# A change to a kernel

A Trainium2 kernel in Tile. Each change is traced through the code before it is run; then its result is given, and at the end why.

## The inputs

From the reference program:

~~~python
D_MODEL = 1024
BATCH = 1
SEQ = 1024
DEPTH = 1
N_META = 16
BLOCK = 128
HEAD_DIM = 64
ROPE_THETA = 10000.0
EPS = 1e-6
NEG_INF = -1e30
SA_HEADS = 8
SA_KV_HEADS = 1
TOPK_MAX = 256
IDX_HEADS = 4
IDX_DIM = 64
SW_HEADS = 8
SW_KV_HEADS = 2
WINDOW = 128
D_FF = 2816
IN_SIZES = (
    SA_HEADS * HEAD_DIM,
    SA_KV_HEADS * HEAD_DIM,
    SA_KV_HEADS * HEAD_DIM,
    IDX_HEADS * IDX_DIM,
    IDX_DIM,
    IDX_HEADS,
    SW_HEADS * HEAD_DIM,
    SW_KV_HEADS * HEAD_DIM,
    SW_KV_HEADS * HEAD_DIM,
    D_MODEL,
    D_MODEL,
)
IN_WIDTH = int(sum(IN_SIZES))
IN_SPLITS = tuple(int(v) for v in np.cumsum(IN_SIZES)[:-1])
kernel_name = "hybrid_dsa_swa_sink_macaron_meta"
_drawn_inputs = setup_inputs
def setup_inputs(seed: int = 0) -> dict:
    key = jax.random.key(seed)
    ks = jax.random.split(key, 20)
    f32 = jnp.float32
    nrm = lambda k, shape, fan_in: jax.random.normal(k, shape, f32) * (fan_in ** -0.5)
    gain = lambda k, shape: 1.0 + 0.01 * jax.random.normal(k, shape, f32)
    L = DEPTH
    return {
        "x": jax.random.normal(ks[0], (BATCH, SEQ, D_MODEL), f32),
        "meta_tokens": jax.random.normal(ks[1], (N_META, D_MODEL), f32),
        "norm_ffn1": gain(ks[2], (L, D_MODEL)),
        "w_ffn1_gate": nrm(ks[3], (L, D_MODEL, D_FF), D_MODEL),
        "w_ffn1_up": nrm(ks[4], (L, D_MODEL, D_FF), D_MODEL),
        "w_ffn1_down": nrm(ks[5], (L, D_FF, D_MODEL), D_FF),
        "norm_mix": gain(ks[6], (L, D_MODEL)),
        "w_in": nrm(ks[7], (L, D_MODEL, IN_WIDTH), D_MODEL),
        "sinks": 0.5 * jax.random.normal(ks[8], (L, SW_HEADS), f32),
        "w_branch_sparse": nrm(ks[9], (L, SA_HEADS * HEAD_DIM, D_MODEL), SA_HEADS * HEAD_DIM),
        "w_branch_swa": nrm(ks[10], (L, SW_HEADS * HEAD_DIM, D_MODEL), SW_HEADS * HEAD_DIM),
        "w_out": nrm(ks[11], (L, D_MODEL, D_MODEL), D_MODEL),
        "norm_ffn2": gain(ks[12], (L, D_MODEL)),
        "w_ffn2_gate": nrm(ks[13], (L, D_MODEL, D_FF), D_MODEL),
        "w_ffn2_up": nrm(ks[14], (L, D_MODEL, D_FF), D_MODEL),
        "w_ffn2_down": nrm(ks[15], (L, D_FF, D_MODEL), D_FF),
        "norm_final": gain(ks[16], (D_MODEL,)),
    }
def setup_inputs(seed=0):
    import zlib
    import numpy as np
    out = dict(_drawn_inputs(seed))
    spreads = {}
    factors = {'norm_ffn1': 8.0, 'norm_mix': 8.0, 'sinks': 8.0, 'norm_ffn2': 8.0, 'norm_final': 5.712}
    for name, (base, spread) in spreads.items():
        noise = np.random.default_rng([zlib.crc32(name.encode()), seed]).standard_normal(out[name].shape)
        drawn = base * np.exp(spread * noise) if base else spread * noise
        out[name] = __import__('jax').numpy.asarray(drawn.astype(out[name].dtype))
    for name, factor in factors.items():
        out[name] = (out[name] * factor).astype(out[name].dtype)
    return out
~~~

## The kernel

This version passes the check below. Parts that the changes do not touch are left out, as marked.

~~~python
from contextlib import ExitStack
import numpy as np
import concourse.bass as bass
import concourse.tile as tile
from concourse import mybir
from concourse._compat import with_exitstack
F16 = mybir.dt.float16
F32 = mybir.dt.float32
I32 = mybir.dt.int32
U16 = mybir.dt.uint16
AF = mybir.ActivationFunctionType
ALU = mybir.AluOpType
P = 128
D = 1024
KD = D // P
SEQ = 1024
META = 16
T = META + SEQ
DFF = 2816
NF = DFF // P
NB = SEQ // P
HD = 64
TOPK = 256
ORDERED = {mybir.EngineType.PE, mybir.EngineType.DVE, mybir.EngineType.Activation, mybir.EngineType.Pool}
NEG = -1e30
MARK = -3e38
EPS = 1e-6
WS = 256.0
HS = 0.25
HW = (528, 512)
HS0 = (0, 528, 1040)
SUB_ALL = (((0, 272), (272, 528)), ((0, 512),))
SUB_TOK = (((0, 512),), ((0, 512),))
F_GROUPS = ((0, 6), (6, 12), (12, 18), (18, 22))
def blocks_of(subs):
    out = []
    for c0, c1 in subs:
        if (c1 - c0) % P:
            out.append((c0, c0 + META))
            c0 += META
        while c0 < c1:
            out.append((c0, c0 + P))
            c0 += P
    return out
@with_exitstack
def layer_kernel(ctx: ExitStack, tc: tile.TileContext, xT, gains, wgu1, wd1, win, wvi, wbs, wbw, wout,
                 wgu2, wd2, sinks, rope, m_swa0, m_swa, m_sp0, eye, out):
    nc = tc.nc
    cst = ctx.enter_context(tc.tile_pool(name="cst", bufs=1))
    big = ctx.enter_context(tc.tile_pool(name="big", bufs=1))
    dram = ctx.enter_context(tc.tile_pool(name="dram", bufs=1, space=bass.MemoryType.DRAM))
    ph = {}
    def open_phase(name):
        ph["stack"] = ExitStack()
        ph["sb"] = ph["stack"].enter_context(tc.tile_pool(name="sb" + name, bufs=1))
        ph["ps"] = ph["stack"].enter_context(
            tc.tile_pool(name="ps" + name, bufs=1, space=bass.MemoryType.PSUM))
        ph["mix"] = name == "mix"
    def close_phase():
        ph["stack"].close()
    def hp(shape, dt, name):
        return big.tile(shape, dt, tag="hp", name=name, bufs=36)
    def ntmp(name):
        return big.tile([P, 528], F32, tag="nt", name=name, bufs=2)
    def tmp(shape, dt, name):
        return ph["sb"].tile(shape, dt, tag="t", name=name, bufs=6)
    def atmp(shape, dt, name):
        return ph["sb"].tile(shape, dt, tag="ta", name=name, bufs=2)
    def mcst(shape, dt, name, bufs=1):
        return ph["sb"].tile(shape, dt, tag=name, name=name, bufs=bufs)
    def mmps(name):
        return ph["ps"].tile([P, 512], F32, tag="mm", name=name, bufs=3)
    def qkps(name):
        return ph["ps"].tile([P, 512], F32, tag="qk", name=name, bufs=2)
    def trps(name):
        if not ph["mix"]:
            return ph["ps"].tile([P, ph["S"], 512], F32, tag="w", name=name, bufs=8 // ph["S"])[:, 0, :]
        return ph["ps"].tile([P, 512], F32, tag="tr", name=name, bufs=2)
    def small(w, name):
        pool = cst if name.startswith("n_") else ph["sb"]
        return pool.tile([P, w], F32, tag=name, name=name, bufs=2)
    def ptile(name):
        return ph["sb"].tile([P, T], F32, tag="P", name=name, bufs=3)
    open_phase("ffn1")
    ph["S"] = 2
    h = [[hp([P, HW[x]], F32, "h") for _ in range(KD)] for x in range(2)]
    def load_h(x):
        for k in range(KD):
            nc.sync.dma_start(h[x][k], xT[k][:, HS0[x]:HS0[x + 1]])
    load_h(0)
    ident = cst.tile([P, P], F32, name="ident")
    nc.sync.dma_start(ident, eye)
    g_all = cst.tile([P, 4, KD], F32, name="g_all")
    nc.sync.dma_start(g_all, gains)
    ones = cst.tile([P, 1], F32, name="ones")
    nc.vector.memset(ones, 1.0)
    def load_raw(src, n):
        st = big.tile([P, 1024], F32, tag="wst", name="wst", bufs=2)
        nc.sync.dma_start(st[:, :n], src)
        return st
    def split_w(sp, st, n):
        nc.scalar.activation(sp[:, 0, :n], st[:, :n], AF.Copy, scale=WS)
        nc.vector.scalar_tensor_tensor(sp[:, 1, :n], st[:, :n], WS, sp[:, 0, :n],
                                       op0=ALU.mult, op1=ALU.subtract)
    def wsp_tile():
        return big.tile([P, 2, 1024], F16, tag="wsp", name="wsp", bufs=4)
    def load_w(src, n, st=None):
        if st is None:
            st = load_raw(src, n)
        sp = wsp_tile()
        split_w(sp, st, n)
        return sp
    def mm3(ps, w, wcols, xt, xcols, start, stop):
        nc.tensor.matmul(ps, w[:, 0, wcols], xt[:, 0, xcols], start=start, stop=False)
        nc.tensor.matmul(ps, w[:, 0, wcols], xt[:, 1, xcols], start=False, stop=False)
        nc.tensor.matmul(ps, w[:, 1, wcols], xt[:, 0, xcols], start=False, stop=stop)
    def proj(ps, w, u, c0, c1):
        nk = len(u)
        for k in range(nk):
            mm3(ps, w, slice(k * P, (k + 1) * P), u[k], slice(c0, c1), k == 0, k == nk - 1)
    def square_into(k, hk, acc):
        w = hk.shape[1]
        if k == 0:
            nc.scalar.activation(acc[:, :w], hk, AF.Square)
        else:
            sq = ntmp("sq")
            nc.scalar.activation(sq[:, :w], hk, AF.Square)
            nc.vector.tensor_add(acc[:, :w], acc[:, :w], sq[:, :w])
    def new_acc():
        return big.tile([P, 528], F32, tag="acc", name="acc", bufs=2)
    def norm_stats(acc, subs):
        bl = blocks_of(subs)
        nb = len(bl)
        ps = trps("nsum")
        for j, (b0, _) in enumerate(bl):
            nc.tensor.matmul(ps[:, j:j + 1], acc[:, b0:b0 + P], ones, start=True, stop=True)
        a = small(8, "n_a")
        nc.vector.tensor_scalar(a[:, :nb], ps[:, :nb], 1.0 / D, EPS, op0=ALU.mult, op1=ALU.add)
        r = small(8, "n_r")
        nc.scalar.activation(r[:, :nb], a[:, :nb], AF.Sqrt)
        nc.vector.reciprocal(r[:, :nb], r[:, :nb])
        e = small(8, "n_e")
        nc.vector.tensor_mul(e[:, :nb], r[:, :nb], r[:, :nb])
        nc.vector.tensor_mul(e[:, :nb], e[:, :nb], a[:, :nb])
        nc.vector.tensor_scalar(e[:, :nb], e[:, :nb], -0.5, 1.5, op0=ALU.mult, op1=ALU.add)
        nc.vector.tensor_mul(r[:, :nb], r[:, :nb], e[:, :nb])
        return r
    def norm_bcast(r, subs):
        bl = blocks_of(subs)
        res = []
        for s0, s1 in subs:
            ps = trps("nbc")
            for j, (b0, b1) in enumerate(bl):
                if s0 <= b0 < s1:
                    nc.tensor.matmul(ps[:, b0 - s0:b1 - s0], r[:, j:j + 1].to_broadcast([P, P]),
                                     ident[:, :b1 - b0], start=True, stop=True)
            res.append((s0, s1, ps))
        return res
    def fpage(shape, dt, name):
        return ph["sb"].tile(shape, dt, tag="fp", name=name, bufs=27)
    def ftmp(name):
        return ph["sb"].tile([P, 528], F32, tag="ft", name=name, bufs=6)
    def fbtmp(name):
        return ph["sb"].tile([P, 528], F32, tag="fb", name=name, bufs=5)
    def wide(name):
        return ph["ps"].tile([P, ph["S"], 512], F32, tag="w", name=name, bufs=8 // ph["S"])
    def norm_u(r, hs, gi, subs, keep=False, saved=None):
        width = hs[0].shape[1]
        u = [hp([P, 2, width], F16, "u") for _ in range(KD)]
        rb = hp([P, width], F32, "rb") if keep else None
        for s0, s1, ps in norm_bcast(r, subs):
            w = s1 - s0
            for k in (range(KD) if saved is None else (0, 4, 1, 5, 2, 6, 3, 7)):
                if saved is not None and k % 4 < 2:
                    t = saved[k] = ftmp("un")
                else:
                    t = ntmp("un")
                nc.vector.scalar_tensor_tensor(t[:, :w], hs[k][:, s0:s1], g_all[:, gi, k:k + 1], ps[:, :w],
                                               op0=ALU.mult, op1=ALU.mult)
                nc.scalar.activation(u[k][:, 0, s0:s1], t[:, :w], AF.Copy)
                nc.vector.tensor_sub(u[k][:, 1, s0:s1], t[:, :w], u[k][:, 0, s0:s1])
            if keep:
                nc.scalar.activation(rb[:, s0:s1], ps[:, :w], AF.Copy)
        return (u, rb) if keep else u
    def ffn(u, rb, hs, gi, wgu, wd, other_half, passes, saved):
        S = ph["S"]
        wa = hs[0][0].shape[1] // S
        wb = 512 // S
        va = lambda t: t[:, :S * wa].rearrange("p (s w) -> p s w", s=S)
        vb = lambda t: t[:, :512].rearrange("p (s w) -> p s w", s=S)
        def split_x(dst, src):
            nc.scalar.activation(dst[:, 0, :], src, AF.Copy)
            nc.vector.tensor_sub(dst[:, 1, :], src, dst[:, 0, :])
        def new_hid(x):
            made[0] += 1
            shape = [P, 2, hs[x][0].shape[1]]
            if made[0] <= 11:
                return fpage(shape, F16, "hid")
            if made[0] <= 19:
                return hp(shape, F16, "hid")
            return big.tile(shape, F16, tag="nt", name="hid", bufs=2)
        made = [0]
        def halves_of(x):
            if x == 0:
                return [(s, s * wa, (s + 1) * wa) for s in range(S)]
            return [(0, 0, 512)]
        def plain(ps, w, tiles, x):
            for s, c0, c1 in halves_of(x):
                proj(ps[:, s, :c1 - c0], w, tiles, c0, c1)
        def pview(ps, x):
            return ps[:, :, :wa] if x == 0 else ps[:, 0:1, :512]
        def tview(t, x):
            return va(t) if x == 0 else t[:, None, :512]
        t_blocks = []
        def plain_pair(f):
            ws = [load_w(wgu[2 * f + i], 1024, raws.pop(0) if raws else None) for i in range(4)]
            vals = [None] * 4
            for x in range(2):
                if x == 1:
                    weights[0] = wide_weights(*jobs[0][1:3])
                    fetch(1)
                    t_blocks.extend(make_t())
                for i in range(2):
                    pg = wide("pg")
                    plain(pg, ws[2 * i], u[x], x)
                    s = fbtmp("silu")
                    nc.scalar.activation(tview(s, x), pview(pg, x), AF.Silu, scale=1.0 / WS)
                    if (x, i) == (0, 1):
                        other_half()
                    pu = wide("pu")
                    plain(pu, ws[2 * i + 1], u[x], x)
                    nc.vector.scalar_tensor_tensor(tview(s, x), pview(pu, x), HS / WS, tview(s, x),
                                                   op0=ALU.mult, op1=ALU.mult)
                    vals[2 * i + x] = s
            return vals
        def combine(a1, b1, a2, b2, t1):
            nc.gpsimd.tensor_sub(vb(t1), vb(b1), va(a1)[:, :, :wb])
            nc.gpsimd.tensor_sub(vb(b1), vb(b2), vb(b1))
            nc.gpsimd.tensor_sub(va(a1)[:, :, :wb], vb(b2), vb(t1))
            nc.gpsimd.tensor_sub(va(a2), va(a2), va(a1))
            return t1, a1, b1, a2
        WT = (512, S * wa, 512, S * wa)
        def make_t():
            res = [[], [], [], []]
            def gained(t, x, k):
                n = hs[x][k].shape[1]
                nc.vector.scalar_tensor_tensor(t[:, :n], hs[x][k], g_all[:, gi, k:k + 1], rb[x],
                                               op0=ALU.mult, op1=ALU.mult)
                return t
# ... lines 250 to 258 left out
                for lst, t, n in zip(res, combine(*tiles, ftmp("t1")), WT):
# ... lines 260 to 263 left out
        def product(ps, w, off, tiles, stride, n, start, stop):
            nk = len(tiles)
            for k in range(nk):
                wc = slice(off + k * P, off + (k + 1) * P)
                for j, (a, y) in enumerate(((0, 0), (0, 1), (1, 0))):
                    for s in range(S):
                        nc.tensor.matmul(ps[:, s, :n], w[:, a, wc], tiles[k][:, y, s * stride:s * stride + n],
                                         start=start and k == 0 and j == 0, stop=stop and k == nk - 1 and j == 2,
                                         skip_group_check=True)
        def sums(s1, s2, s3, s4, a11, a12, a21, a22):
            nc.vector.tensor_add(s1, a21, a22)
            nc.vector.tensor_sub(s2, s1, a11)
            nc.vector.tensor_sub(s3, a11, a21)
            nc.vector.tensor_sub(s4, a12, s2)
        def parts_of(x1, x2, x3, x4, n):
            return (x1, 0), (x1, n), (x2, 0), (x2, n), (x3, 0), (x3, n), (x4, 0)
        def high(sp, st, n):
            nc.scalar.activation(sp[:, 0, :n], st[:, :n], AF.Copy, scale=WS)
        def low(sp, st, n):
            nc.vector.scalar_tensor_tensor(sp[:, 1, :n], st[:, :n], WS, sp[:, 0, :n],
                                           op0=ALU.mult, op1=ALU.subtract)
        def sum_tiles():
            return [ph["sb"].tile([P, 1024], F32, tag="wS", name=n_, bufs=2) for n_ in ("sa", "sb")]
        def late_tiles():
            return (ph["sb"].tile([P, 2, 1024], F16, tag="ws", name="x3", bufs=2),
                    ph["sb"].tile([P, 2, 512], F16, tag="w4", name="x4", bufs=2))
# ... lines 290 to 303 left out
        weights, fetched = {}, {}
        def fetch(i):
            if i < len(jobs):
                n = 2 * jobs[i][3]
                fetched[i] = [load_raw(src, n) for src in jobs[i][1:3]]
# ... lines 309 to 336 left out
        def pump(t):
            while todo and t > 0:
                cost, step = todo.pop(0)
                step()
                t -= cost
        def drain():
            pump(1e9)
        def fast(weights, blocks, order):
            a11, a12, s2, s3, s1, s4, a22 = weights
            b11, b21, b22, t1, t2, t3, t4 = blocks
            what = {"p1": ("pa", a11, b11, wa, wa, True), "p6": ("pb", s2, t2, wa, wa, True),
                    "p7": ("pc", s3, t3, wb, wb, True), "p5": ("pd", s1, t1, wb, wb, True),
                    "c11": ("pa", a12, b21, wa, wa, False), "p74": ("pc", a22, t4, wa, wa, False),
                    "p53": ("pd", s4, b22, wb, wb, False)}
            banks = {}
            share = sum(c for c, _ in todo) / len(order)
            for name in order:
                bank, w, tiles, stride, n, start = what[name]
                if bank not in banks:
                    banks[bank] = wide(bank)
                ps = banks[bank]
                product(ps, *w, tiles, stride, n, start, True)
                pump(share)
                yield name, ps[:, :, :n]
            drain()
        UP = ("p1", "p6", "p7", "p5", "c11", "p74", "p53")
        DOWN = ("p1", "p7", "p5", "p6", "c11", "p74", "p53")
        turn = [0]
        def joint(blocks, order):
            i = turn[0]
            turn[0] += 1
            own = prepare(i + 1)
            todo.extend(own[:7] + tail[:4] + own[7:10] + tail[4:] + own[10:])
            tail.clear()
            return fast(weights.pop(i), blocks, order)
        def half_products(m, blocks, first, done):
            make = fbtmp if m else ftmp
            for what, ps in joint(blocks, UP):
# ... lines 375 to 381 left out
                elif what == "p7":
                    c22 = make("c22")
                    nc.vector.tensor_add(vb(c22), ps, va(base)[:, :, :wb])
                elif what == "p5":
                    nc.vector.tensor_add(vb(c22), ps, vb(c22))
                    done(3, c22, vb(c22))
                elif what == "p74":
                    c21 = make("c21")
                    nc.vector.tensor_add(va(c21), ps, va(base))
                    done(2, c21, va(c21))
                else:
                    c12 = va(base)[:, :, :wb]
                    nc.vector.tensor_add(c12, ps, c12)
                    done(1, base, c12)
        def gate_part(blocks):
            gates = [None] * 4
            def first(ps):
                t = ftmp("g11")
                nc.scalar.activation(va(t), ps, AF.Silu, scale=1.0 / WS)
                gates[0] = (t, va(t))
            def done(i, t, v):
                if i == 1:
                    c = ftmp("g12")
                    nc.scalar.activation(vb(c), v, AF.Silu, scale=1.0 / WS)
                    gates[1] = (c, vb(c))
                else:
                    nc.scalar.activation(v, v, AF.Silu, scale=1.0 / WS)
                    gates[i] = (t, v)
            half_products(0, blocks, first, done)
            return gates
        def up_part(blocks, gates):
            def done(i, v):
                g = gates[i][1]
                nc.vector.scalar_tensor_tensor(g, v, HS / WS, g, op0=ALU.mult, op1=ALU.mult)
            half_products(1, blocks, lambda ps: done(0, ps), lambda i, t, v: done(i, v))
            return [g[0] for g in gates]
        def add_down(d, x, ps, w, src=None):
            hv = va(hs[0][d])[:, :, :w] if x == 0 else vb(hs[1][d])
            nc.vector.scalar_tensor_tensor(hv, ps, DS, hv, op0=ALU.mult, op1=ALU.add)
        DS = 0.5 / (HS * WS)
        def fast_down(d, blocks):
            for what, ps in joint(blocks, DOWN):
                if what == "p1":
                    base = fbtmp("base")
                    nc.scalar.activation(va(base), ps, AF.Copy, scale=DS)
                elif what == "p6":
                    nc.vector.scalar_tensor_tensor(va(base), ps, DS, va(base), op0=ALU.mult, op1=ALU.add)
                    nc.gpsimd.tensor_add(vb(hs[1][d + 1]), vb(hs[1][d + 1]), va(base)[:, :, :wb])
                else:
                    e, x, w = {"c11": (d, 0, wa), "p7": (d + 1, 1, wb), "p5": (d + 1, 1, wb),
                               "p74": (d + 1, 0, wa), "p53": (d, 1, wb)}[what]
                    add_down(e, x, ps, w)
                    if what == "p74":
                        nc.gpsimd.tensor_add(va(hs[0][e]), va(hs[0][e]), va(base))
                    elif what == "p53":
                        nc.gpsimd.tensor_add(vb(hs[1][e]), vb(hs[1][e]), va(base)[:, :, :wb])
        jobs = []
        for f0, f1 in F_GROUPS:
# ... lines 440 to 445 left out
            if f1 < NF:
                for d in range(0, KD, 2):
                    o = 2 * f0 * P
                    jobs.append(("d", wd[d // 2][:, o:o + 2 * n], wd[d // 2][:, o + 2 * n:o + 4 * n], n))
        def split_later(lst, t, x, when=None):
            dst = new_hid(x)
            lst.append(dst)
            n = dst.shape[2]
            when = todo if when is None else when
            when.append((0, lambda: nc.scalar.activation(dst[:, 0, :], t[:, :n], AF.Copy)))
            when.append((0.7, lambda: nc.vector.tensor_sub(dst[:, 1, :], t[:, :n], dst[:, 0, :])))
        vals = plain_pair(0)
        blocks = (u[0][:4], u[0][4:], u[1][4:]) + tuple(t_blocks)
        with tc.manual_schedule(engines=ORDERED):
            for f0, f1 in F_GROUPS:
                last = f1 == NF
                made[0] = 0
                hid = []
                down = [[] for _ in range(7)]
                for f in range(f0, f1, 2):
                    if f:
                        vals = up_part(blocks, gates)
                    for i, c in enumerate((vals[0], vals[2], vals[3])):
                        split_later(down[i], c, i // 2)
                    if last:
# ... lines 471 to 475 left out
                    else:
                        spare = (ftmp if f == 0 else fbtmp)("t1")
                        quads = vals
                        todo.append((0, lambda: combine(*quads, spare)))
                        for i, t in ((0, spare), (2, vals[1]), (1, vals[0]), (3, vals[2])):
                            split_later(down[3 + i], t, i % 2 ^ 1, tail)
                    if f < NF - 2:
                        gates = gate_part(blocks)
                if not last:
                    for d in range(0, KD, 2):
                        fast_down(d, down)
        ready = None
        for x, subs, done in passes:
            c0, c1 = subs[0][0], subs[-1][1]
            full = c1 - c0 == hs[x][0].shape[1]
            acc = new_acc()
            for d in range(KD):
                nd = (f1 - f0) * P
                w = load_w(wd[d // 2][:, 2 * f0 * P + d % 2 * nd:2 * f0 * P + (d % 2 + 1) * nd], nd)
# ... lines 495 to 501 left out
                nc.vector.scalar_tensor_tensor(hv, pv, DS, hv, op0=ALU.mult, op1=ALU.add)
                square_into(d, hs[x][d][:, c0:c1], acc[:, c0:])
                if d == 0:
                    warm = small(1, "n_warm")
                    nc.scalar.activation(warm, acc[:, c0:c0 + 1], AF.Sqrt)
                if ready and d == 0:
                    r = norm_stats(*ready[:2])
                if ready and d == 1:
                    ready[2](r)
            ready = acc, subs, done
        return acc
    u1, rb1 = [], []
    def ffn1_norm(x):
        acc = new_acc() if x == 0 else acc_b
        for k in range(KD if x == 0 else 0):
            square_into(k, h[x][k], acc)
        u, rb = norm_u(norm_stats(acc, SUB_ALL[x]), h[x], 0, SUB_ALL[x], keep=True, saved=saved1 if x else None)
        u1.append(u)
        rb1.append(rb)
    saved1 = {}
    raws = [load_raw(wgu1[i], 1024) for i in range(2)]
    load_h(1)
    ffn1_norm(0)
    acc_b = new_acc()
    for k in range(KD):
        sq = acc_b if k == 0 else ftmp("sq")
        nc.gpsimd.tensor_mul(sq[:, :512], h[1][k], h[1][k])
        if k:
            nc.gpsimd.tensor_add(acc_b[:, :512], acc_b[:, :512], sq[:, :512])
    u2 = []
    hsp = dram.tile([KD, P, T], F32, name="hspill")
    def mix_norm(x, r):
        u2.append(norm_u(r, h[x], 1, SUB_ALL[x]))
        for k in range(KD):
            nc.sync.dma_start(hsp[k][:, HS0[x]:HS0[x + 1]], h[x][k])
    acc = ffn(u1, rb1, h, 0, wgu1, wd1, lambda: ffn1_norm(1),
              ((0, SUB_ALL[0], lambda r: mix_norm(0, r)), (1, SUB_ALL[1], None)), saved1)
    close_phase()
    open_phase("mix")
    cos, sin = [], []
    for lst, i in ((cos, 0), (sin, 1)):
        for x in range(2):
            t = hp([P, HW[x]], F32, "cs")
            nc.sync.dma_start(t, rope[i][:, HS0[x]:HS0[x + 1]])
            lst.append(t)
    msk0 = mcst([P, META + P], F32, "msk0")
    nc.sync.dma_start(msk0, m_swa0)
    msk1 = mcst([P, 2 * P], F32, "msk1")
    nc.sync.dma_start(msk1, m_swa)
# ... lines 551 to 559 left out
        for c0, c1 in subs:
# ... lines 561 to 574 left out
    def stack_q(ys, qt):
        scr = dram.tile([2, 2, P, 512], F16, tag="qscr", name="qscr", bufs=3)
        for half in range(2):
            nc.sync.dma_start(scr[:, half].rearrange("l r t -> r l t"), ys[half][:, :, :512])
        rows = scr.rearrange("l h (p j) t -> (l h p) j t", j=4)
        for i in range(2):
            nc.sync.dma_start(qt[i], rows[:, 2 * i:2 * i + 2, :])
    def stack_k(ys, kts, w):
        scr = dram.tile([2, P, 2, w], F16, tag=f"kscr{w}", name="kscr")
        for half in range(2):
            nc.sync.dma_start(scr[half], ys[half][:, :, :w])
        rows = scr.rearrange("h (p j) l t -> (h p) j l t", j=4)
        for j in range(4):
            for dup in range(2):
                nc.sync.dma_start(kts[j][64 * dup:64 * dup + 64, :, :w], rows[:, j])
    def q_half(w1, w2, x):
        qt = [hp([P, 2, 512], F16, "q") for _ in range(2)]
        c0 = META if x == 0 else 0
        stack_q(rope_split(w1, w2, x, ((c0, c0 + 512),)), qt)
        return qt
    kt = [[hp([P, 2, HW[x]], F16, "k") for _ in range(4)] for x in range(2)]
    qi, qs, qa = [], [], []
    VW = 196
# ... lines 598 to 600 left out
    def k_half(x):
        w1, w2 = load_w(win[0], 1024), load_w(win[1], 1024)
        stack_k(rope_split(w1, w2, x, SUB_ALL[x]), kt[x], HW[x])
    def q_groups(xs, first, n):
        res = [[] for _ in xs]
        for g in range(n):
            w1 = load_w(win[first + 2 * g], 1024)
            w2 = load_w(win[first + 2 * g + 1], 1024)
            for lst, x in zip(res, xs):
                lst.append(q_half(w1, w2, x))
        return res
# ... lines 612 to 632 left out
    def by_drop(b):
        return P * (b + 1) + META - TOPK < TOPK
    def v_meta(col_of):
        vm = mcst([P, 2, 512], F16, "vm")
        nc.gpsimd.memset(vm, 0.0)
        for hh in range(8):
            o = col_of(hh)
            nc.sync.dma_start(vm[16 * hh:16 * hh + 16, :, 64 * hh:64 * hh + 64], vt[0:16, :, 0, o:o + 64])
        return vm
    def pieces(w):
        n = -(-w // 512)
        step = -(-w // (n * 16)) * 16
        return [(c, min(w, c + step)) for c in range(0, w, step)]
    def qk(ps, qs, hh, b, head, c0, c1):
        lhs = qs[b // 4][hh // 4][(hh % 4) // 2][:, hh % 2, (b % 4) * P:(b % 4 + 1) * P]
        for x in range(2):
            s0, s1 = max(c0, HS0[x]), min(c1, HS0[x + 1])
            if s0 < s1:
                for hl in range(2):
                    nc.tensor.matmul(ps[:, s0 - c0:s1 - c0], lhs, kt[x][head][:, hl, s0 - HS0[x]:s1 - HS0[x]],
                                     start=hl == 0, stop=hl == 1)
    KA, KI, KS = 0, 1, 2
    sc = {}
    def score(b):
        w = META + P * (b + 1)
        raw = ph["sb"].tile([P, w], F32, tag=f"sc{b}", name=f"sc{b}")
        view = raw[:, ::-1] if by_drop(b) else raw
        wq = wn if by_drop(b) else wi
        for c0, c1 in pieces(w):
# ... lines 662 to 675 left out
    def by_max(b):
        w = META + P * (b + 1)
        raw, view = sc[b]
        drop = by_drop(b)
        for r in range((w - TOPK if drop else TOPK) // 8):
            m8 = small(8, f"m8_{b}")
            nc.vector.max(m8, raw)
            nc.vector.match_replace(out=raw, in_to_replace=m8, in_values=raw, imm_value=MARK)
        nc.vector.tensor_scalar(raw, raw, -2e38, NEG, op0=ALU.is_lt if drop else ALU.is_gt, op1=ALU.mult)
        if w - TOPK < P:
            nc.vector.tensor_add(view[:, w - P:], view[:, w - P:], sp0[:, META:])
    def search(bs):
        n = len(bs)
        nm = f"s{bs[0]}"
        def st(name, dt=I32, bufs=1):
            return mcst([P, n], dt, nm + name, bufs)
# ... lines 692 to 694 left out
        def accept(bias):
            s = st("S", F32, 2)
            for j, b in enumerate(bs):
                w = META + P * (b + 1)
                junk = ph["sb"].tile([P, T], F16, tag="jk", name="jk", bufs=1)
                nc.scalar.activation(junk[:, :w], sc[b][0], AF.Sign, bias=bias[:, j:j + 1],
                                     accum_out=s[:, j:j + 1])
            d = st("d", bufs=2)
            nc.vector.tensor_tensor(out=d, in0=s, in1=thr, op=ALU.is_ge)
            return d
# ... lines 705 to 720 left out
        for j, b in enumerate(bs):
            w = META + P * (b + 1)
            junk = ph["sb"].tile([P, T], F16, tag="jk", name="jk", bufs=1)
# ... lines 724 to 726 left out
        half = key.bitcast(U16).rearrange("p (n t) -> p n t", t=2)
        low, carry = st("low", F32), st("car", F32)
        nc.vector.tensor_tensor(out=low, in0=half[:, :, 0], in1=cnt, op=ALU.add)
        nc.vector.tensor_scalar(carry, low, 65536.0, None, op0=ALU.is_ge)
# ... lines 731 to 735 left out
    def select(b, kth):
        w = META + P * (b + 1)
        raw = sc[b][0]
        gt = ph["sb"].tile([P, T], F16, tag="jk", name="gt", bufs=1)[:, :w]
        eq = ph["sb"].tile([P, T], F16, tag="eq", name="eq", bufs=1)[:, :w]
# ... lines 741 to 749 left out
        nc.vector.tensor_scalar(raw, eq, -1.0, -NEG, op0=ALU.add, op1=ALU.mult)
    def transposed(srcs, pt, base):
        for i in range(0, len(srcs), 4):
            part = srcs[i:i + 4]
            n = len(part) * P
            ps = trps("ptr")
            for j, s in enumerate(part):
                nc.tensor.transpose(ps[:, j * P:(j + 1) * P], s, ident)
            o = (base + i) * P
            nc.scalar.activation(pt[:, 0, o:o + n], ps[:, :n], AF.Copy)
            nc.vector.tensor_sub(pt[:, 1, o:o + n], ps[:, :n], pt[:, 0, o:o + n])
    def mm_pv(ps, pt, po, v, start, stop=False):
        for n, (a, c) in enumerate(((0, 0), (1, 0), (0, 1))):
            nc.tensor.matmul(ps, pt[:, a, po:po + P], v[c], start=start and n == 0, stop=stop and n == 2,
                             skip_group_check=True)
    def finish(pv, rec, oT, b):
        o = atmp([P, 8, HD], F32, "o")
        nc.vector.tensor_mul(o, pv.rearrange("p (h d) -> p h d", h=8), rec[:, :, None].to_broadcast([P, 8, HD]))
        of = o.rearrange("p h d -> p (h d)")
        ps = trps("otr")
        for c in range(4):
            nc.tensor.transpose(ps[:, c * P:(c + 1) * P], of[:, c * P:(c + 1) * P], ident)
        q0 = (b % 4) * P
        psv = ps.rearrange("p (c q) -> p c q", c=4)
        nc.scalar.activation(oT[:, 0, :, q0:q0 + P], psv, AF.Copy)
        nc.vector.tensor_sub(oT[:, 1, :, q0:q0 + P], psv, oT[:, 0, :, q0:q0 + P])
    def pttile(name):
        return ph["sb"].tile([P, 2, 1024], F16, tag="PT", name=name, bufs=2)
    def swa_block(b, qs, oT):
        c0 = 0 if b == 0 else META + P * (b - 1)
        c1 = META + P * (b + 1)
# ... lines 781 to 806 left out
        pv = ph["ps"].tile([P, 512], F32, tag="pv", name="pv_s", bufs=1)
        first = True
# ... lines 809 to 828 left out
    def meta_pv(pv, pm, vm):
        pmt = mcst([P, 2, P], F16, "pmt")
        transposed([pm.rearrange("p h m -> p (h m)")], pmt, 0)
        mm_pv(pv, pmt, 0, (vm[:, 0, :], vm[:, 1, :]), False, stop=True)
    def sparse_block(b, qa, oT):
# ... lines 834 to 839 left out
        pv = ph["ps"].tile([P, 512], F32, tag="pv", name="pv_b", bufs=1)
# ... lines 841 to 864 left out
    def new_oT():
        return ph["sb"].tile([P, 2, 4, 512], F16, tag="oT", name="oT", bufs=3)
    def gated(x, gw, bw, oT):
        pg = mmps("p_gate")
        c0 = META if x == 0 else 0
        proj(pg, gw, u2[x], c0, c0 + 512)
        gt = tmp([P, 528], F32, "gt")
        nc.scalar.activation(gt[:, :512], pg, AF.Tanh, scale=0.5 / WS)
        pb = mmps("p_br")
        for c in range(4):
            for n, (a, y) in enumerate(((0, 0), (0, 1), (1, 0))):
                nc.tensor.matmul(pb, bw[:, a, c * P:(c + 1) * P], oT[:, y, c, :],
                                 start=c == 0 and n == 0, stop=c == 3 and n == 2)
        return gt, pb
# ... lines 879 to 897 left out
    def swa_merge(d):
        gw, bw = load_w(win[12 + d], 1024), load_w(wbw[d], 512)
        for x in range(2):
            mg = hp([P, 512], F32, "mg")
            gt, pb = gated(x, gw, bw, oT_w[x])
            nc.vector.scalar_tensor_tensor(mg, gt[:, :512], 1.0, pb, op0=ALU.add, op1=ALU.mult)
            merged[x].append(mg)
# ... lines 905 to 928 left out
    h2, u3, rb3, saved2 = [], [], [], {}
    def ffn2_norm(x, acc):
        u, rb = norm_u(norm_stats(acc, SUB_TOK[x]), h2[x], 2, SUB_TOK[x], keep=True, saved=saved2 if x else None)
        u3.append(u)
        rb3.append(rb)
# ... lines 934 to 948 left out
        acc = new_acc()
        c0 = META if x == 0 else HS0[1]
# ... lines 951 to 963 left out
    def write_out(x, c0, c1, r):
        (s0, s1, ps), = norm_bcast(r, ((c0, c1),))
        w = c1 - c0
        for k in range(KD):
            t = ftmp("yo")
            nc.vector.scalar_tensor_tensor(t[:, :w], h2[x][k][:, c0:c1], g_all[:, 3, k:k + 1], ps[:, :w],
                                           op0=ALU.mult, op1=ALU.mult)
            nc.sync.dma_start(out[k * P:(k + 1) * P, 512 * x + c0:512 * x + c1], t[:, :w])
    def last_pass(x, c0, c1):
        return x, ((c0, c1),), lambda r: write_out(x, c0, c1, r)
    passes = [last_pass(0, 0, 512), last_pass(1, 0, 512)]
    acc = ffn(u3, rb3, h2, 2, wgu2, wd2, lambda: ffn2_norm(1, acc), passes, saved2)
    x, subs, done = passes[-1]
    done(norm_stats(acc, subs))
    close_phase()
def _layout(inputs):
    a = {k: np.ascontiguousarray(v) for k, v in inputs.items()}
    def chunks(w):
        kin, n = w.shape
        return np.ascontiguousarray(w.reshape(kin // P, P, n // P, P).transpose(2, 1, 0, 3)).reshape(
            n // P, P, kin)
    xT = np.concatenate([a["meta_tokens"], a["x"][0]], axis=0).T
# ... lines 986 to 988 left out
    def gu(n):
        s = np.stack([chunks(a[f"w_ffn{n}_gate"][0]), chunks(a[f"w_ffn{n}_up"][0])], axis=1)
        return np.ascontiguousarray(s.reshape(2 * NF, P, D))
    def down(n):
        c = chunks(a[f"w_ffn{n}_down"][0])
        c = c.reshape(KD // 2, 2, P, NF, P)
        parts = []
        for f0, f1 in F_GROUPS[:-1]:
            ev, od = c[:, :, :, f0:f1:2], c[:, :, :, f0 + 1:f1:2]
            parts += [ev[:, 0], od[:, 0], ev[:, 1], od[:, 1]]
        parts += [c[:, 0, :, F_GROUPS[-1][0]:], c[:, 1, :, F_GROUPS[-1][0]:]]
        return np.ascontiguousarray(np.concatenate(parts, axis=2)).reshape(KD // 2, P, 2 * DFF)
# ... lines 1001 to 1004 left out
    qa, ka, va, qi, ki, wi, qs, ks, vs, ga, gb = [w[:, off[i]:off[i + 1]] for i in range(11)]
    def halves(heads):
        return [np.stack([x[:, 32 * i:32 * i + 32] for x in heads], axis=2).reshape(D, P) for i in range(2)]
    def heads(x, lo, hi):
        return [x[:, HD * i:HD * (i + 1)] for i in range(lo, hi)]
    cols = halves([ka, ki] + heads(ks, 0, 2)) + halves(heads(qi, 0, 4))
# ... lines 1011 to 1034 left out
_ORDER = ["xT", "gains", "wgu1", "wd1", "win", "wvi", "wbs", "wbw", "wout", "wgu2", "wd2", "sinks", "rope",
          "m_swa0", "m_swa", "m_sp0", "eye"]
def kernel(**inputs):
# ... lines 1038 to 1042 left out
    for name in _ORDER:
        arr = np.ascontiguousarray(r[name])
        arrays[f"in_{name}_dram"] = arr
        args.append(nc.dram_tensor(f"in_{name}_dram", arr.shape, mybir.dt.from_np(arr.dtype),
                                   kind="ExternalInput").ap())
    args.append(nc.dram_tensor("out_0_dram", (D, SEQ), F32, kind="ExternalOutput").ap())
# ... lines 1049 to 1054 left out
~~~

## The check

Each version is built for the chip and then run in the instruction-level simulator with its race detector on. The run must end, and the outputs must be finite and agree with the reference within bounds. A version can fail by a data race, a semaphore race, a deadlock, NaN or inf, wrong values, a read of memory that it has not written, or a refusal by the build. The simulator fills memory that was never written with NaN and refuses most reads of bytes that still belong to an earlier tile. Tile gives a tile its slot at its first write; tiles of one tag take their slots in the order in which the code first writes them, while other ready work may be reordered; a deadlock over slots is found when the kernel is built. The race detector takes semaphore waits and drains, with what follows from them, as order. Queue order serves between TensorE's matmuls and transposes, except in the row-tile case below; on another engine it does not order a compute instruction's write after an earlier compute instruction's read, whatever the distance. It also counts as data races, when nothing orders them, two engines on one PSUM bank and 32-partition quadrant, reads included; two matmuls from different row tiles of one tiling mode into one bank and quadrant; and two Pool instructions in which different Q7 cores both read or both write the same 16 partitions, the cores being counted from each operand's start partition. A wait on an engine's compute instruction covers its earlier compute instructions. Most reads of SBUF or PSUM bytes last written under another tensor's name are refused, padding included.

## Change 1, to the kernel above

~~~diff
--- before.py
+++ after.py
@@ -84,10 +84,9 @@
     open_phase("ffn1")
     ph["S"] = 2
     h = [[hp([P, HW[x]], F32, "h") for _ in range(KD)] for x in range(2)]
-    def load_h(x):
-        for k in range(KD):
-            nc.sync.dma_start(h[x][k], xT[k][:, HS0[x]:HS0[x + 1]])
-    load_h(0)
+    CUT = 272
+    for k in range(KD):
+        nc.sync.dma_start(h[0][k][:, :CUT], xT[k][:, :CUT])
     ident = cst.tile([P, P], F32, name="ident")
     nc.sync.dma_start(ident, eye)
     g_all = cst.tile([P, 4, KD], F32, name="g_all")
@@ -140,11 +139,12 @@
         nc.scalar.activation(r[:, :nb], a[:, :nb], AF.Sqrt)
         nc.vector.reciprocal(r[:, :nb], r[:, :nb])
         e = small(8, "n_e")
-        nc.vector.tensor_mul(e[:, :nb], r[:, :nb], r[:, :nb])
-        nc.vector.tensor_mul(e[:, :nb], e[:, :nb], a[:, :nb])
-        nc.vector.tensor_scalar(e[:, :nb], e[:, :nb], -0.5, 1.5, op0=ALU.mult, op1=ALU.add)
-        nc.vector.tensor_mul(r[:, :nb], r[:, :nb], e[:, :nb])
+        newton(r[:, :nb], e[:, :nb], a[:, :nb])
         return r
+    def newton(r, e, a):
+        nc.vector.scalar_tensor_tensor(e, r, -0.5, r, op0=ALU.mult, op1=ALU.mult)
+        nc.vector.tensor_mul(e, e, a)
+        nc.vector.scalar_tensor_tensor(r, e, 1.5, r, op0=ALU.add, op1=ALU.mult)
     def norm_bcast(r, subs):
         bl = blocks_of(subs)
         res = []
@@ -347,7 +347,7 @@
             what = {"p1": ("pa", a11, b11, wa, wa, True), "p6": ("pb", s2, t2, wa, wa, True),
                     "p7": ("pc", s3, t3, wb, wb, True), "p5": ("pd", s1, t1, wb, wb, True),
                     "c11": ("pa", a12, b21, wa, wa, False), "p74": ("pc", a22, t4, wa, wa, False),
-                    "p53": ("pd", s4, b22, wb, wb, False)}
+                    "p53": ("pd", s4, b22, wb, wb, False), "p3": ("pb", s4, b22, wb, wb, True)}
             banks = {}
             share = sum(c for c, _ in todo) / len(order)
             for name in order:
@@ -393,6 +393,32 @@
                     c12 = va(base)[:, :, :wb]
                     nc.vector.tensor_add(c12, ps, c12)
                     done(1, base, c12)
+        def first_products(m, blocks, first, done):
+            for what, ps in joint(blocks, FIRST):
+                if what == "p1":
+                    base = fbtmp("base")
+                    nc.scalar.activation(va(base), ps, AF.Copy)
+                elif what == "p3":
+                    c12 = ftmp("c12")
+                    nc.scalar.activation(vb(c12), ps, AF.Copy)
+                elif what == "c11":
+                    first(ps)
+                elif what == "p7":
+                    c22 = ftmp("c22")
+                    nc.vector.tensor_add(vb(c22), ps, va(base)[:, :, :wb])
+                elif what == "p5":
+                    nc.vector.tensor_add(vb(c22), ps, vb(c22))
+                    nc.vector.tensor_add(vb(c12), ps, vb(c12))
+                elif what == "p6":
+                    nc.vector.tensor_add(vb(c22), ps[:, :, :wb], vb(c22))
+                    done(3, c22, vb(c22))
+                    nc.vector.tensor_add(va(base), ps, va(base))
+                    nc.vector.tensor_add(vb(c12), va(base)[:, :, :wb], vb(c12))
+                    done(1, c12, vb(c12))
+                else:
+                    c21 = ftmp("c21")
+                    nc.vector.tensor_add(va(c21), ps, va(base))
+                    done(2, c21, va(c21))
         def gate_part(blocks):
             gates = [None] * 4
             def first(ps):
@@ -454,7 +480,224 @@
             when = todo if when is None else when
             when.append((0, lambda: nc.scalar.activation(dst[:, 0, :], t[:, :n], AF.Copy)))
             when.append((0.7, lambda: nc.vector.tensor_sub(dst[:, 1, :], t[:, :n], dst[:, 0, :])))
-        vals = plain_pair(0)
+        def first_pair():
+            sl = ((0, 0, 272), (0, 272, 528), (1, 0, 512))
+            W = [wide("pw") for _ in range(4)]
+            bank = lambda i, s: W[i][:, s % 2, :sl[s][2] - sl[s][1]]
+            acc = [new_acc(), new_acc()]
+            u = [[hp([P, 2, HW[x]], F16, "u") for _ in range(KD)] for x in range(2)]
+            un = [[None] * KD, [None] * KD]
+            vals = [None] * 4
+            sp = [wsp_tile() for _ in range(4)]
+            sqs = {}
+            nb = [3, 2, 4]
+            r_, a_ = {}, {}
+            def sq(s, k):
+                x, c0, c1 = sl[s]
+                if k == 0:
+                    t = acc[x][:, c0:c1]
+                else:
+                    t = sqs[s, k] = (ntmp if k % 2 else fbtmp)("sq")[:, :c1 - c0]
+                nc.scalar.activation(t, hs[x][k][:, c0:c1], AF.Square)
+            def add(s, k):
+                x, c0, c1 = sl[s]
+                nc.vector.tensor_add(acc[x][:, c0:c1], acc[x][:, c0:c1], sqs.pop((s, k)))
+            def whi(i):
+                nc.scalar.activation(sp[i][:, 0, :], raws[i], AF.Copy, scale=WS)
+            def wlo(i):
+                nc.vector.scalar_tensor_tensor(sp[i][:, 1, :], raws[i], WS, sp[i][:, 0, :],
+                                               op0=ALU.mult, op1=ALU.subtract)
+            def nblocks(s):
+                x, c0, c1 = sl[s]
+                return blocks_of(((c0, c1),))
+            def stats(s, ps):
+                x, c0, c1 = sl[s]
+                for j, (b0, _) in enumerate(nblocks(s)):
+                    nc.tensor.matmul(ps[:, j:j + 1], acc[x][:, b0:b0 + P], ones, start=True, stop=True)
+                a_[s] = small(8, "n_a")
+                r_[s] = small(8, "n_r")
+                nc.vector.tensor_scalar(a_[s][:, :nb[s]], ps[:, :nb[s]], 1.0 / D, EPS, op0=ALU.mult, op1=ALU.add)
+                nc.scalar.activation(r_[s][:, :nb[s]], a_[s][:, :nb[s]], AF.Sqrt)
+            def root(s):
+                n = nb[s]
+                nc.vector.reciprocal(r_[s][:, :n], r_[s][:, :n])
+                newton(r_[s][:, :n], small(8, "n_e")[:, :n], a_[s][:, :n])
+            def spread(s, ps, copy):
+                x, c0, c1 = sl[s]
+                for j, (b0, b1) in enumerate(nblocks(s)):
+                    nc.tensor.matmul(ps[:, b0 - c0:b1 - c0], r_[s][:, j:j + 1].to_broadcast([P, P]),
+                                     ident[:, :b1 - b0], start=True, stop=True)
+                ps = ps[:, :c1 - c0]
+                if copy:
+                    t = ftmp("rb")[:, :c1 - c0]
+                    nc.scalar.activation(t, ps, AF.Copy)
+                    return t
+                return ps
+            rb = {}
+            def un_(s, k):
+                x, c0, c1 = sl[s]
+                if un[x][k] is None:
+                    mk = (hp if k < 4 else fpage) if x == 0 else None
+                    un[x][k] = mk([P, 528], F32, "tu") if x == 0 else (
+                        fpage([P, 528], F32, "tu") if k < 4 else ftmp("tu"))
+                nc.vector.scalar_tensor_tensor(un[x][k][:, c0:c1], hs[x][k][:, c0:c1], g_all[:, gi, k:k + 1], rb[s],
+                                               op0=ALU.mult, op1=ALU.mult)
+            def uhi(s, k):
+                x, c0, c1 = sl[s]
+                nc.scalar.activation(u[x][k][:, 0, c0:c1], un[x][k][:, c0:c1], AF.Copy)
+            def ulo(s, k):
+                x, c0, c1 = sl[s]
+                nc.vector.tensor_sub(u[x][k][:, 1, c0:c1], un[x][k][:, c0:c1], u[x][k][:, 0, c0:c1])
+            count = {}
+            def mm(s, i, k):
+                x, c0, c1 = sl[s]
+                n = count[s, i] = count.get((s, i), 0) + 1
+                mm3(bank(i, s), sp[i], slice(k * P, (k + 1) * P), u[x][k], slice(c0, c1), n == 1, n == KD)
+            def silu(s, i):
+                x, c0, c1 = sl[s]
+                j = 2 * i + x
+                if vals[j] is None:
+                    vals[j] = fbtmp("silu")
+                nc.scalar.activation(vals[j][:, c0:c1], bank(2 * i, s), AF.Silu, scale=1.0 / WS)
+            def times(s, i):
+                x, c0, c1 = sl[s]
+                v = vals[2 * i + x][:, c0:c1]
+                nc.vector.scalar_tensor_tensor(v, bank(2 * i + 1, s), HS / WS, v, op0=ALU.mult, op1=ALU.mult)
+            for k in range(KD):
+                sq(0, k)
+                if k:
+                    add(0, k)
+            stats(0, W[0][:, 1, :])
+            whi(0)
+            root(0)
+            rb[0] = spread(0, W[1][:, 1, :], False)
+            un_(0, 0), uhi(0, 0), ulo(0, 0)
+            wlo(0), whi(1)
+            mm(0, 0, 0)
+            for k in (1, 2):
+                un_(0, k), uhi(0, k), ulo(0, k), mm(0, 0, k)
+            wlo(1), whi(2), sq(1, 0)
+            for k in (0, 1, 2):
+                mm(0, 1, k)
+            for k in (3, 4):
+                un_(0, k), uhi(0, k), ulo(0, k), sq(1, k - 2), mm(0, 0, k), mm(0, 1, k)
+            wlo(2), whi(3)
+            add(1, 1), add(1, 2)
+            for k in range(5):
+                mm(0, 2, k)
+            un_(0, 5), uhi(0, 5), ulo(0, 5), sq(1, 3), sq(1, 4)
+            for i in range(3):
+                mm(0, i, 5)
+            wlo(3)
+            raws.clear()
+            for k in range(6):
+                mm(0, 3, k)
+            add(1, 3), add(1, 4)
+            un_(0, 6), uhi(0, 6), ulo(0, 6)
+            for k in (5, 6, 7):
+                sq(1, k), add(1, k)
+            for i in range(4):
+                mm(0, i, 6)
+            stats(1, W[0][:, 1, :])
+            un_(0, 7), uhi(0, 7), ulo(0, 7)
+            root(1)
+            for i in range(4):
+                mm(0, i, 7)
+            rb[1] = spread(1, W[3][:, 1, :], True)
+            for k in range(KD):
+                un_(1, k), uhi(1, k), ulo(1, k)
+                for i in range(4):
+                    mm(1, i, k)
+                if k == 1:
+                    silu(0, 0), silu(0, 1)
+                    times(0, 0), times(0, 1)
+                    sq(2, 0), sq(2, 1)
+                if k == 2:
+                    warm = small(1, "n_warm")
+                    nc.scalar.activation(warm, a_[1][:, 0:1], AF.Sqrt)
+                if k > 1 and k < 5:
+                    sq(2, 2 * k - 2), sq(2, 2 * k - 1) if k < 5 else None
+                    add(2, 2 * k - 3), add(2, 2 * k - 2)
+                if k == 5:
+                    add(2, 7)
+                    stats(2, W[0][:, 0, :])
+                if k == 6:
+                    root(2)
+                    rb[2] = spread(2, W[1][:, 0, :], True)
+            tb = [[None] * 4 for _ in range(4)]
+            order = (0, 4, 1, 5, 2, 6, 3, 7)
+            src = {}
+            for n, k in enumerate(order):
+                un_(2, k), uhi(2, k), ulo(2, k)
+                if n == 0:
+                    silu(1, 0), silu(1, 1)
+                if n == 2:
+                    times(1, 0), times(1, 1)
+                if n < 6:
+                    for i in range(4):
+                        mm(2, i, k)
+            for i in range(4):
+                for k in order[6:]:
+                    mm(2, i, k)
+            for i in range(4):
+                t1 = ftmp("t1")
+                combine(un[0][i], un[1][i], un[0][i + 4], un[1][i + 4], t1)
+                for j, t in enumerate((t1, un[0][i], un[1][i], un[0][i + 4])):
+                    src[j, i] = t
+            r1, r2 = load_raw(jobs[0][1], 1024), load_raw(jobs[0][2], 1024)
+            x1a, x1b = (fpage([P, 2, 512], F16, "x1") for _ in range(2))
+            x2 = wsp_tile()
+            sa, sb = sum_tiles()
+            x3, x4 = late_tiles()
+            lo, hi = slice(0, 512), slice(512, 1024)
+            weights[0] = ((x1a, 0), (x1b, 0)) + parts_of(x2, x2, x3, x4, 512)[2:]
+            v = nc.vector
+            def split(j, i):
+                n = WT[j]
+                dst = tb[j][i] = fpage([P, 2, n], F16, "tb")
+                split_x(dst, src[j, i][:, :n])
+            for x1, half in ((x1a, lo), (x1b, hi)):
+                high(x1, r1[:, half], 512), low(x1, r1[:, half], 512)
+            v.tensor_add(sb[:, lo], r2[:, lo], r2[:, hi])
+            v.tensor_sub(sa[:, lo], sb[:, lo], r1[:, lo])
+            split(0, 0), split(2, 0)
+            v.tensor_sub(sa[:, hi], r1[:, lo], r2[:, lo])
+            v.tensor_sub(sb[:, hi], r1[:, hi], sa[:, lo])
+            silu(2, 0), silu(2, 1)
+            high(x3, sb, 1024), low(x3, sb, 1024)
+            split(1, 0), split(3, 0)
+            split(0, 1), split(2, 1)
+            times(2, 0), times(2, 1)
+            high(x2, sa, 1024), low(x2, sa, 1024)
+            split(1, 1)
+            high(x4, r2[:, hi], 512), low(x4, r2[:, hi], 512)
+            for j in (0, 2, 1):
+                split(j, 2)
+            for j in (2, 0, 1):
+                split(j, 3)
+            for i in (1, 2, 3):
+                split(3, i)
+            fetch(1)
+            return vals, u, tb
+        def first_gate(blocks):
+            gates = [None] * 4
+            def first(ps):
+                t = ftmp("g11")
+                nc.scalar.activation(va(t), ps, AF.Silu, scale=1.0 / WS)
+                gates[0] = (t, va(t))
+            def done(i, t, v):
+                nc.scalar.activation(v, v, AF.Silu, scale=1.0 / WS)
+                gates[i] = (t, v)
+            first_products(0, blocks, first, done)
+            return gates
+        FIRST = ("p1", "p3", "c11", "p7", "p5", "p6", "p74")
+        if u is None:
+            with tc.manual_schedule(engines=ORDERED):
+                vals, u, t_blocks = first_pair()
+            parts = [first_gate]
+        else:
+            vals = plain_pair(0)
+            parts = [gate_part]
         blocks = (u[0][:4], u[0][4:], u[1][4:]) + tuple(t_blocks)
         with tc.manual_schedule(engines=ORDERED):
             for f0, f1 in F_GROUPS:
@@ -480,7 +723,7 @@
                         for i, t in ((0, spare), (2, vals[1]), (1, vals[0]), (3, vals[2])):
                             split_later(down[3 + i], t, i % 2 ^ 1, tail)
                     if f < NF - 2:
-                        gates = gate_part(blocks)
+                        gates = (parts.pop() if parts else gate_part)(blocks)
                 if not last:
                     for d in range(0, KD, 2):
                         fast_down(d, down)
@@ -510,32 +753,23 @@
                     ready[2](r)
             ready = acc, subs, done
         return acc
-    u1, rb1 = [], []
-    def ffn1_norm(x):
-        acc = new_acc() if x == 0 else acc_b
-        for k in range(KD if x == 0 else 0):
-            square_into(k, h[x][k], acc)
-        u, rb = norm_u(norm_stats(acc, SUB_ALL[x]), h[x], 0, SUB_ALL[x], keep=True, saved=saved1 if x else None)
-        u1.append(u)
-        rb1.append(rb)
-    saved1 = {}
     raws = [load_raw(wgu1[i], 1024) for i in range(2)]
-    load_h(1)
-    ffn1_norm(0)
-    acc_b = new_acc()
+    for i in (2, 3):
+        raws.append(ph["sb"].tile([P, 1024], F32, tag="wS", name="wst", bufs=2))
+    nc.sync.dma_start(raws[2], wgu1[2])
     for k in range(KD):
-        sq = acc_b if k == 0 else ftmp("sq")
-        nc.gpsimd.tensor_mul(sq[:, :512], h[1][k], h[1][k])
-        if k:
-            nc.gpsimd.tensor_add(acc_b[:, :512], acc_b[:, :512], sq[:, :512])
+        nc.sync.dma_start(h[0][k][:, CUT:], xT[k][:, CUT:HS0[1]])
+    nc.sync.dma_start(raws[3], wgu1[3])
+    for k in range(KD):
+        nc.sync.dma_start(h[1][k], xT[k][:, HS0[1]:])
     u2 = []
     hsp = dram.tile([KD, P, T], F32, name="hspill")
     def mix_norm(x, r):
         u2.append(norm_u(r, h[x], 1, SUB_ALL[x]))
         for k in range(KD):
             nc.sync.dma_start(hsp[k][:, HS0[x]:HS0[x + 1]], h[x][k])
-    acc = ffn(u1, rb1, h, 0, wgu1, wd1, lambda: ffn1_norm(1),
-              ((0, SUB_ALL[0], lambda r: mix_norm(0, r)), (1, SUB_ALL[1], None)), saved1)
+    acc = ffn(None, None, h, 0, wgu1, wd1, None,
+              ((0, SUB_ALL[0], lambda r: mix_norm(0, r)), (1, SUB_ALL[1], None)), None)
     close_phase()
     open_phase("mix")
     cos, sin = [], []
~~~

### Trace

1. Hunks, in diff order.
   - The loads of `h[0]` are cut at column 272 (tag hp).
   - `newton` replaces four DVE operations (n_r, n_e, n_a).
   - `fast` gains "p3" in bank pair "pb".
   - `first_products` is new (tags fb, ft).
   - `first_pair` and `first_gate` are new (PSUM tag w; SBUF tags hp, fp, ft, fb, nt, acc, wsp, wst, wS, ws, w4, n_a, n_r, n_e, n_warm).
   - The choice between `plain_pair` and `first_pair` is new.
   - `parts.pop()` picks the first gate.
   - `ffn1_norm` and the Pool squares are removed. Four raws are loaded, two of them under tag wS. The remaining parts of `h` are loaded later.

2. Loads. `h[0][k][:, :CUT]` covers 0..272, `[:, CUT:]` covers 272..528, and `h[1][k]` covers 528..1040. These are full tiles, under their own names. `raws` ends as `wgu1[0..3]`, the gate and up weights of f=0 and f=1, which are the four `plain_pair(0)` took. `raws.clear()` empties the same list that `raws.pop(0)` used to empty.

3. `newton`. e = (r·-0.5)·r, then e·a, then (e+1.5)·r. This is r(1.5-0.5ar²), the old result. The in-place write is elementwise at the same addresses. Closed.

4. Statistics. `blocks_of(((0,272),))` gives (0,16), (16,144), (144,272), which is 3. Slice (272,528) gives 2 and (0,512) gives 4, so `nb = [3, 2, 4]` is right. The stationary slices end at 272, 528 and 512, inside the written parts of acc. Adds for s=0 are 1..7. For s=1: squares 0; 1,2; 3,4; 5,6,7, and adds 1,2; 3,4; 5,6,7, before `stats(1,...)`. For s=2: squares 0,1; 2,3; 4,5; 6,7, and adds 1,2; 3,4; 5,6; then 7 at k=5, just before `stats(2,...)`.

5. PSUM. Four `wide` tiles of two banks take all 8 banks, and bufs is 4. Does a stat or broadcast land on a live sum? `stats(0)` and `stats(1)` use W[0] bank 1, and `rb[0]` is W[1] bank 1. Slice 0 accumulates in bank 0 of each tile. `rb[0]` is last read by `un_(0, 7)`, before `mm(1, 1, 0)`. `spread(1, W[3][:, 1, :], True)` is copied out before `mm(1,3,0)`. `stats(2)` on W[0] bank 0 follows `silu(0, 0)` at k=1, and `spread(2)` on W[1] bank 0 follows `times(0, 0)`. Each reuse is traced after its reader, on a tracked overlap, so Tile places the wait. No two engines are left unordered on one bank; a neighbouring bank is a separate RAM (the Trainium skill, PSUM — Partial Sum Buffer).

6. Matmul groups. For s=0, i=0 meets k=0; 1,2; 3,4; 5; 6; 7. For i=1: 0-2; 3,4; 5; 6; 7. For i=2: 0-4; 5; 6; 7. For i=3: 0-5; 6; 7. Each count is 8, so start falls at n=1 and stop at n=8. For s=2, six from the loop plus `order[6:]` make 8. Open groups lie in different 2 KiB banks, so a start clears no other group's bits (same page).

7. Is a slot wanted before its release, with four engines held to code order?
   - hp: 16 h, 16 u and 4 tu make 36 of 36. Later, `u[1][:4]` and the 4 tu are free, leaving 28, and the eight hp hids fit.
   - fp: 4+4 tu, 2 x1 and 16 tb make 26 of 27. The first gate's 7 hids find one free slot plus the 8 tu slots, whose last readers are the splits before them.
   - ft: rb[1], rb[2] and four tu make 6 of 6. The first t1 takes rb[1]'s slot, last read by `un_(1, 7)`; the second takes rb[2]'s; the third and fourth take un[1][4] and un[1][5], last read by combine 0 and 1. All are earlier in the code.

8. Remaining tags.
   - nt: sq(2,3) is written while sq(2,1) lives; sq(2,5) follows add(2,1), and sq(2,7) follows add(2,3). At most 2 are live.
   - fb: 2 vals plus at most two squares at once, then 4 vals plus `base`, exactly 5. The old `base` was an ft tile at this point, if the left-out lines of `half_products` have it so; this is the tight one, but `sq` tiles are gone by add(2,7), and nothing else in `first_products` takes fb. `spare` for f=0 is ft.
   - ft in the gate: spare, c12, g11, c22, c21 make 5 of 6.
   - n_a: the third needs a_[0], last read in `root(0)`. The warm read of a_[1] names a written column.
   - wsp: x2 is the fifth, written after every mm. wst: r1 and r2 follow `wlo(1)`. wS: sa and sb follow `wlo(3)`. The pairs from `fetch(1)` wait on r1 and r2, whose readers do not depend on them.

9. Weight parts. r1 is a11|a12 and r2 is a21|a22. `sb[lo]` = a21+a22 = s1, `sa[lo]` = s1-a11 = s2, `sa[hi]` = a11-a21 = s3, `sb[hi]` = a12-s2 = s4, as in `sums`. `parts_of(...)[2:]` gives (x2,0), (x2,512), (x3,0), (x3,512), (x4,0), which `fast` unpacks as s2, s3, s1, s4, a22. Every part is written before `first_gate`. The body of `wide_weights` is left out, so the comparison rests on `sums` and the unpacking.

10. Blocks. `combine(un[0][i], un[1][i], un[0][i+4], un[1][i+4], t1)` gives T1=B12-B11, T3=B22-B12, T2=B22-T1, T4=B21-T2. The src order t1, un[0][i], un[1][i], un[0][i+4] matches the return, with widths `WT` = 512, 528, 512, 528 on bytes all written. The split list is (0,0),(2,0),(1,0),(3,0),(0,1),(2,1),(1,1), then three, three and three, 16 in all. The combine writes un in place after `uhi` and `ulo` have been traced, so those reads are waited for.

11. `first_products` by hand. base=M1; c12=M3; pa then adds a12·b21, giving c11. c22 = M7+M1, +M5, +M6, which is U3+M5. c12 = M3+M5, then + (M1+M6). c21 = (M7+A22·T4) + (M1+M6). All four match the Winograd sums. Does the order of the p6 branch spoil base? c22 takes ps directly, having had M1 already, so M6 enters once. "pb" is written twice with start True; p3's ACT copy is traced before p6's product. In "pc", p7 covers 256 columns and p74 covers 264; columns 256..263 had bits cleared by p7's start, so they are overwritten, as the rule says for flags 0.

12. Layouts and legality. gates = (va g11, vb c12, va c21, vb c22), which is what `up_part` and `combine` want. Each new DVE operation has at most one PSUM input, Pool touches only SBUF, and new operands start at partition 0. vals are filled by slices 0 and 1 for x=0 and slice 2 for x=1, before `split_later` reads 528 or 512 columns.

13. Names. `u`, `vals` and `t_blocks` are rebound in ffn before `blocks`. `saved` None and `rb` None are named in printed code only on the plain path; `make_t` and `prepare` are partly left out. The second FFN still takes `plain_pair` and `gate_part`.

14. Weighing. No fault was found. The riskiest new access is `base = fbtmp("base")` in a full fb tag beside four live vals, closed by `add(2, 7)` releasing the last square; next is the reuse of W[1] bank 0 by `spread(2)`, closed by `times(0, 0)`. The forecast is that the version passes, with the remaining doubt in left-out lines and in exactly full tags.

Verdict before the run: it passes the check (chance of passing: 83 in 100).

### Result

The version passed the check. It also gave the right result on a Trainium2 chip.

## Why change 1 passed

A near version deadlocked:

~~~text
DeadlockException: Deadlock detected!
Tile wst_683 (needed by I-684, InstDMACopy from kernel.py::98) is waiting for a slot of tag 'wst' (without tag= or offset=, a tile's tag is its name) of pool 'big' (bufs=2); all of that tag's slots are held by wst_101, wst_99.
If the tiles on a line above must be live at the same time, raise bufs= for their tag or give some of them another tag.
  line 1282, in kernel: with tile.TileContext(nc) as tc:
~~~

From that version to this one:

~~~diff
--- before.py
+++ after.py
@@ -590,4 +590,5 @@
                 mm(0, i, 5)
             wlo(3)
+            raws.clear()
             for k in range(6):
                 mm(0, 3, k)
~~~

The easiest place to break is the list `raws`. `first_pair` reads it by index, `whi(i)` and `wlo(i)` with `raws[i]`, so nothing shortens it. The old path used `raws.pop(0) if raws else None`. The second `ffn` call passes `u3`, so it takes `plain_pair(0)`, which still pops from the same list. With four entries left it would split the first FFN's tiles instead of loading `wgu2`.

`raws.clear()`, after `wlo(3)` has traced the last read, keeps this right. `raws` is then empty, and `plain_pair` passes None to `load_w`, which calls `load_raw`.

The near version differs by that line alone. Its message says that `wst_683` waits while `wst_101` and `wst_99` hold both slots. Those are likely the first two entries of `raws`, and `wst_683` likely `r1`, the next `load_raw` in the code. A tile is released only after all its accessors, and these two would have readers in the second FFN. Those readers write `wsp` tiles, and tiles of one tag take their slots in the order in which the code first writes them, so they come after `x2`, which is computed from `r1` and so needs the new load: a cycle. The rule of slots and waiting comes from the message; who still reads the tiles comes from the code. Had it been built, the second FFN would have used `wgu1` chunks (not run).

The trace in hindsight. The forecast was right, but no step tested what decides the near case. Step 2 noted that "`raws.clear()` empties the same list", and step 13 that the second FFN "still takes `plain_pair`"; neither joined the two. Step 8 closed wst with "r1 and r2 follow `wlo(1)`", looking only at readers inside `first_pair`.

Step 14 is false in "closed by `add(2, 7)` releasing the last square": `sq(2, 7)` is an odd k and takes `ntmp`; the last fb square is `sq(2, 6)`, released by `add(2, 6)`.

Step 8's "The old `base` was an ft tile" is false: the left-out lines of `half_products` take `base` from `fbtmp`, as `first_products` does; step 9 rests on left-out lines of `wide_weights`. The pass settles the doubts over full tags.

To carry over. When a change replaces a consumer that pops a shared Python list by one that indexes it, look for a later call that still pops it: leftover tiles gain late readers and keep their slots.
